# A change to a kernel

A Trainium2 kernel in Tile for eight cores. Each change is traced through the code before it is run; then its result is given, and at the end why.

## The inputs

From the reference program:

~~~python
D_MODEL = 1024
BATCH = 1
SEQ = 512
DEPTH = 2
GRID_W = 64
CTX_LEN = 256
EPS = 1e-6
D_MIX = D_MODEL
A_WIDTH = D_MIX // 4
A_HEADS = 4
A_HEAD_DIM = A_WIDTH // A_HEADS
CHUNK = 128
B_WIDTH = D_MIX // 2
SSM_GROUP = 16
SSM_GROUPS = B_WIDTH // SSM_GROUP
SSM_STATE = 64
C_WIDTH = D_MIX - A_WIDTH - B_WIDTH
POOL_WINDOWS = (2, 4, 8, 16)
POOL_GROUP = C_WIDTH // len(POOL_WINDOWS)
D_IN = 2 * A_WIDTH + B_WIDTH + C_WIDTH
D_FF = ((-(-8 * D_MODEL // 3) + 255) // 256) * 256
kernel_name = "hybrid_gmlp_s5_pool_dit_prefix"
~~~

## The kernel

This version passes the check below. Parts that the changes do not touch are left out, as marked.

~~~python
import math
import ml_dtypes
import numpy as np
import concourse.bass as bass
from concourse import mybir
BF = mybir.dt.bfloat16
F32 = mybir.dt.float32
ALU = mybir.AluOpType
ACT = mybir.ActivationFunctionType
GROUPS = [list(range(8))]
EPS = 1e-6
CORES = ("core_a", "core_b", "hbm")
MAGIC = 12582912.0
TWO_PI = 6.283185
def input_shard_spec():
    return {
        "x": (None, CORES, None),
        "ctx": (None, CORES, None),
        "w_mod": (None, None, CORES),
        "b_mod": (None, CORES),
        "sgu_w": (None, ("core_a", "core_b"), None, None),
        "ssm_lam_re": (None, None, CORES, None),
# ... lines 23 to 30 left out
def _constants():
    bf = ml_dtypes.bfloat16
    ident = np.eye(128, dtype=np.float32)
# ... lines 34 to 36 left out
    wins = (2, 4, 8, 16)
    def pmat(n, w):
        t = np.arange(n)
        lo = np.clip(t - w // 2, 0, n)
        hi = np.clip(t - w // 2 + w, 0, n)
        m = np.zeros((n, n), np.float32)
        for i in range(n):
            m[i, lo[i]:hi[i]] = 1.0 / (hi[i] - lo[i])
        return (m - np.eye(n, dtype=np.float32)).T
# ... lines 46 to 54 left out
    omega = 1.0 / (10000.0 ** (np.arange(quarter, dtype=np.float32) / quarter))
    def enc(n):
        a = np.arange(n, dtype=np.float32)[:, None] * omega
        return np.concatenate([np.sin(a), np.cos(a)], -1).astype(np.float32)
    er = enc(8).reshape(8, 4, 128).transpose(0, 2, 1).copy()
# ... lines 60 to 63 left out
    kv = np.tile(np.arange(96, dtype=np.float32)[None], (128, 1))
    cf = np.concatenate([ec, sign, halfpi, kv, mask], 1).astype(np.float32)
    return cb.astype(bf), pctx.reshape(8, 32, 1024).astype(bf), er, np.ascontiguousarray(cf)
def kernel(tc, ins, outs):
# ... lines 68 to 72 left out
    er_d = nc.inline_tensor(er_np, name="k_er")
    cf_d = nc.inline_tensor(cf_np, name="k_cf")
    V, S, P, T = nc.vector, nc.scalar, nc.gpsimd, nc.tensor
    from contextlib import ExitStack
    es = ExitStack()
    const = es.enter_context(tc.sbuf_pool(name="const", bufs=1))
    wk = es.enter_context(tc.sbuf_pool(name="wk", bufs=1))
    wp = es.enter_context(tc.sbuf_pool(name="wp", bufs=1))
    fw = es.enter_context(tc.sbuf_pool(name="fw", bufs=6))
    ps = es.enter_context(tc.psum_pool(name="ps", bufs=8))
    def bank(name):
        t = ps.tile([128, 512], F32, name=name, tag="bank")
        return t
    def bank_bf(name):
        return ps.tile([128, 1024], BF, name=name, tag="bank")
    NCB = cb_np.shape[1]
    cb = const.tile([128, NCB], BF, name="cb")
    ident = cb[:, 0:128]
    selbase = cb[:, 128:368]
    plat = cb[:, 368:624].rearrange("p (w t) -> p w t", w=4)
    vrow = wk.tile([128, 128], BF, name="vrow")
    V.memset(vrow[:], 0.0)
    D = nc.sync
    chain = []
    def bulk(dst, src):
        q = nc.sync.dma_start(out=dst, in_=src)
        if len(chain) >= 3:
            tc.add_manual_dep(q.ins, chain[-3].name, mybir.DependencyInfo(mybir.DependencyClass.Sync, mybir.DependencyReason.DATA), reason="bulk queue depth")
        chain.append(q.ins)
    lamrow = wk.tile([32, 2, 64], BF, name="lamrow")
    lre = ins["ssm_lam_re"][:, :, :, :].rearrange("l d g p -> (l d g) p")
    lim = ins["ssm_lam_im"][:, :, :, :].rearrange("l d g p -> (l d g) p")
    ldt = wk.tile([128, 16], BF, name="ldt")
    bx = wk.tile([128, 16, 16], BF, name="bx")
    by = wk.tile([128, 16, 16], BF, name="by")
    bre = ins["ssm_b_re"][:, :, :, :, :].rearrange("l d g p h -> p (l d g) h")
    bim = ins["ssm_b_im"][:, :, :, :, :].rearrange("l d g p h -> p (l d g) h")
    crow = wk.tile([64, 4, 2, 64], BF, name="crow")
    crow2 = wk.tile([64, 4, 2, 64], BF, name="crow2")
    cre = ins["ssm_c_re"][:, :, :, :, :].rearrange("l d g h p -> (g h) (l d) p")
    cim = ins["ssm_c_im"][:, :, :, :, :].rearrange("l d g h p -> (g h) (l d) p")
    dsk = wk.tile([16, 8], BF, name="dsk")
    sgub = const.tile([96, 2, 4], BF, name="sgub")
    wmod = [None, None]
    def load_wmod(l):
        v = ins["w_mod"][l].rearrange("(k p) n -> p k n", p=128)
        wmod[l] = []
        for a in range(0, 8, 4):
            t = fw.tile([128, 4, 768], BF, name="wmod", tag="fw")
            bulk(t[:, 0:2], v[:, a:a + 2])
            bulk(t[:, 2:4], v[:, a + 2:a + 4])
            wmod[l].append(t)
    xrow = wk.tile([96, 1024], BF, name="xrow", tag="xrow")
    cf = const.tile([128, 362], F32, name="cf")
    sgw = wk.tile([128, 2, 128], BF, name="sgw")
    er = const.tile([128, 4], F32, name="er")
    pctx = const.tile([96, 4, 8, 32], BF, name="pctx")
    poolw = const.tile([64, 2, 4, 64], BF, name="poolw")
    with nc.allow_non_contiguous_dma(reason="small parameter tables"):
        D.dma_start(out=lamrow[0:16, 0], in_=lre)
        D.dma_start(out=lamrow[16:32, 0], in_=lim)
        S.dma_start(out=vrow[0:8, :], in_=ins["c"][0].rearrange("(a b) -> a b", b=128))
        S.dma_start(out=vrow[8:16, :], in_=ins["c_ctx"][:].rearrange("(a b) -> a b", b=128))
        S.dma_start(out=vrow[16:28, :], in_=ins["b_mod"][:, :].rearrange("l (a b) -> (l a) b", b=128))
        D.dma_start(out=cb[:], in_=cb_d[:, :])
        for n_i, nm in enumerate(("norm_mix_pre", "norm_mix_post", "norm_ffn_pre", "norm_ffn_post")):
            S.dma_start(out=vrow[28 + 16 * n_i:44 + 16 * n_i, :], in_=ins[nm][:, :].rearrange("l (a b) -> (l a) b", b=128))
        S.dma_start(out=vrow[92:100, :], in_=ins["glu_b"][:, :].rearrange("l (a b) -> (l a) b", b=128))
        S.dma_start(out=vrow[100:104, :], in_=ins["pool_scale"][:, :].rearrange("l (a b) -> (l a) b", b=128))
        D.dma_start(out=xrow[0:64, :], in_=ins["x"][0])
        D.dma_start(out=xrow[64:96, :], in_=ins["ctx"][0])
        P.dma_start(out=ldt[:], in_=ins["ssm_log_dt"][:, :, :].rearrange("l d g -> (l d g)").partition_broadcast(128))
        P.dma_start(out=cf[:], in_=cf_d[:, :])
        P.dma_start(out=bx[0:64], in_=bre)
        P.dma_start(out=bx[64:128], in_=bim)
        P.dma_start(out=crow[:, :, 0], in_=cre)
        P.dma_start(out=crow[:, :, 1], in_=cim)
        pid = nc.gpsimd.partition_id()
        P.dma_start(out=er[:], in_=er_d[bass.ds(pid, 1)].rearrange("a p f -> p (a f)"))
        load_wmod(0)
        P.dma_start(out=dsk[:], in_=ins["ssm_d"][:, :, :].rearrange("l g h -> h (l g)"))
        P.dma_start(out=sgw[:], in_=ins["sgu_w"][:, :, :, :].rearrange("l o p q -> p (l o) q"))
# ... lines 155 to 158 left out
        P.dma_start(out=sgub[64:96, 0], in_=ins["sgu_b"][0, :, bass.ds(q4, 32)].rearrange("h t -> t h"))
        P.dma_start(out=pctx[64:96], in_=pctx_d[bass.ds(pid, 1)].rearrange("a p (w r t) -> p (a w) r t", w=4, r=8))
        P.dma_start(out=poolw[:], in_=ins["pool_w"][:, :, :, :].rearrange("l i a b -> a l i b"))
# ... lines 162 to 166 left out
    ones = const.tile([128, 128], BF, name="ones")
    V.memset(ones[:], 1.0)
    epst = const.tile([128, 1], F32, name="epst")
    V.memset(epst[:], EPS)
    dum = const.tile([1, 2], F32, name="dum")
    V.memset(dum[:], 1.0)
    selin = const.tile([64, 4, 240], BF, name="selin")
    selout = const.tile([128, 8, 112], BF, name="selout")
    for g in range(4):
        V.tensor_scalar(selin[:, g], selbase[0:64, :], mask[0:64, g:g + 1], None, ALU.mult)
    for t in range(8):
        V.tensor_scalar(selout[:, t], selbase[:, 64:176], mask[:, t:t + 1], None, ALU.mult)
    def preload(func, dep):
        S.activation(dum[:, 0:1], dep, func, bias=dum[:, 1:2], scale=0.0)
    W = {}
    def load_mix(l):
        win = wp.tile([128, 8, 1280], BF, name="win", tag="win")
        v = ins["w_in"][l].rearrange("(k p) n -> p k n", p=128)
        for lo, hi in ((512, 1024), (0, 512), (1024, 1280)):
            bulk(win[:, 0:4, lo:hi], v[:, 0:4, lo:hi])
            bulk(win[:, 4:8, lo:hi], v[:, 4:8, lo:hi])
        W["win", l] = win
    def load_mix2(l):
        gw = wp.tile([128, 4, 512], BF, name="gluw", tag="gluw")
        bulk(gw[:], ins["glu_w"][l].rearrange("(k p) n -> p k n", p=128))
        W["glu", l] = gw
        wo = wp.tile([128, 8, 1024], BF, name="wout", tag="wout")
        v = ins["w_out"][l].rearrange("(k p) n -> p k n", p=128)
        for a in range(0, 8, 2):
            bulk(wo[:, a:a + 2], v[:, a:a + 2])
        W["out", l] = wo
    FG = [(a, min(4, 22 - a)) for a in range(0, 22, 4)]
    def load_ffn(l):
        vg = ins["ffn_w_gate"][l].rearrange("(k p) n -> p k n", p=128)
        vu = ins["ffn_w_up"][l].rearrange("(k p) n -> p k n", p=128)
        vd = ins["ffn_w_down"][l].rearrange("(k p) n -> p k n", p=128)
        for gi, (a, n) in enumerate(FG):
            g = fw.tile([128, 8, 512], BF, name="fg", tag="fw")
            for h in (0, 4):
                bulk(g[:, h:h + 4, 0:n * 128], vg[:, h:h + 4, a * 128:(a + n) * 128])
            u = fw.tile([128, 8, 512], BF, name="fu", tag="fw")
            for h in (0, 4):
                bulk(u[:, h:h + 4, 0:n * 128], vu[:, h:h + 4, a * 128:(a + n) * 128])
            W["g", l, gi], W["u", l, gi] = g, u
        for gi, (a, n) in enumerate(FG):
            d = fw.tile([128, 4, 1024], BF, name="fd", tag="fw")
            for h in range(0, n, 2):
                bulk(d[:, h:h + 2], vd[:, a + h:a + h + 2])
            W["d", l, gi] = d
    load_mix(0)
    load_wmod(1)
    load_mix2(0)
    pv = bank_bf("pv")
    T.transpose(pv[:, 0:128], vrow[:, :], ident)
    vcol = const.tile([128, 128], F32, name="vcol")
    V.tensor_copy(vcol[:], pv[:, 0:128])
    def gain(n_i, l):
        return vcol[:, 28 + 16 * n_i + 8 * l:36 + 16 * n_i + 8 * l]
    scb = const.tile([128, 8, 2], BF, name="scb")
    S.activation(scb[:].rearrange("p k v -> p v k"), vcol[:, 0:16].rearrange("p (v k) -> p v k", v=2), ACT.Silu)
    px = [bank_bf("px0"), bank_bf("px1")]
    xT = const.tile([128, 8, 96], F32, name="xT")
# ... lines 229 to 236 left out
    MOD = {}
    def modulation(l):
        pm = bank("pm")
        for j in range(6):
            for k in range(8):
                T.matmul(pm[:, 2 * j:2 * j + 2], wmod[l][k // 4][:, k % 4, 128 * j:128 * j + 128], scb[:, k, :], start=(k == 0), stop=(k == 7))
        ms = wk.tile([128, 6, 2], F32, name="ms", tag="ms%d" % l)
        V.tensor_tensor(ms[:], pm[:, 0:12].rearrange("p (j v) -> p j v", v=2),
                        vcol[:, 16 + 6 * l:22 + 6 * l].unsqueeze(2).to_broadcast([128, 6, 2]), ALU.add)
        ma = const.tile([128, 8, 6, 2], F32, name="ma%d" % l)
        with tc.collective(replica_groups=GROUPS, shared_outs=[ma[:]], sems=1) as cc:
            inc = cc.remote_dma_broadcast_einops(ma[:], ms[:], remote_sem=cc.sems[0], repeat="R p j v -> S p R j v")
            cc.wait_inc(cc.sems[0], 16, acquire=[ma[:]])
        mv = ma[:].rearrange("p r j v -> p (r j) v")
        m = const.tile([128, 4, 8, 2], F32, name="mm%d" % l)
        def gb(n_i):
            return gain(n_i, l).unsqueeze(2).to_broadcast([128, 8, 2])
        V.scalar_tensor_tensor(m[:, 0], mv[:, 8:16], 1.0, gb(0), ALU.add, ALU.mult)
        V.tensor_tensor(m[:, 1], mv[:, 16:24], gb(1), ALU.mult)
        V.scalar_tensor_tensor(m[:, 2], mv[:, 32:40], 1.0, gb(2), ALU.add, ALU.mult)
        V.tensor_tensor(m[:, 3], mv[:, 40:48], gb(3), ALU.mult)
        MOD[l] = dict(A1=m[:, 0], B1=mv[:, 0:8], G1=m[:, 1], A2=m[:, 2], B2=mv[:, 24:32], G2=m[:, 3])
    mhalf = const.tile([128, 4], F32, name="mhalf")
    V.memset(mhalf[:], -0.5)
    def rstd_of(sq, nt, after):
        pr_ = bank("pr")
        for k in range(8):
            T.matmul(pr_[:, 0:nt], ones[:], sq[:, k, 0:nt], start=(k == 0), stop=(k == 7))
        r = wk.tile([128, 96], F32, name="rstd", tag="rstd", bufs=2)
        S.activation(r[:, 0:nt], pr_[:, 0:nt], ACT.Sqrt, bias=epst[:], scale=1.0 / 1024.0)
        if after is not None:
            preload(after, r[0:1, 0:1])
        q = wk.tile([128, 96], F32, name="rinv", tag="rinv", bufs=2)
        V.reciprocal(q[:, 0:nt], r[:, 0:nt])
        return q
    def spans(nt):
        return ((0, 0, 64), (1, 64, 96)) if nt > 64 else ((0, 0, 64),)
    def prenorm(l, which, nt, after):
        A, B = MOD[l]["A%d" % which], MOD[l]["B%d" % which]
        sq = wk.tile([128, 8, 96], BF, name="sq", tag="sq")
        for i in (0, 4):
            S.activation(sq[:, i:i + 4, 0:nt], xT[:, i:i + 4, 0:nt], ACT.Square)
        xa = wk.tile([128, 8, 96], F32, name="xa", tag="h1")
        for v, lo, hi in spans(nt):
            V.tensor_tensor(xa[:, :, lo:hi], xT[:, :, lo:hi], A[:, :, v:v + 1].to_broadcast([128, 8, hi - lo]), ALU.mult)
        r = rstd_of(sq, nt, after)
        h = wk.tile([128, 8, 96], BF, name="hT", tag="hT", bufs=2)
        for i in (0, 4):
            V.tensor_tensor(xa[:, i:i + 4, 0:nt], xa[:, i:i + 4, 0:nt], r[:, 0:nt].unsqueeze(1).to_broadcast([128, 4, nt]), ALU.mult)
        for i in (0, 4):
            for v, lo, hi in spans(nt):
                (P if i and v == 0 else V).tensor_tensor(h[:, i:i + 4, lo:hi], xa[:, i:i + 4, lo:hi], B[:, i:i + 4, v:v + 1].to_broadcast([128, 4, hi - lo]), ALU.add)
        return h
    def postnorm(l, which, pa, pb, nt):
        G = MOD[l]["G%d" % which]
        sq = wk.tile([128, 8, 96], BF, name="sq", tag="sq")
        pv_ = [b[:, 0:4 * nt].rearrange("p (k t) -> p k t", k=4) for b in (pa, pb)]
        fg = wk.tile([128, 8, 96], F32, name="fgn", tag="h1")
        for i in range(2):
            S.activation(sq[:, 4 * i:4 * i + 4, 0:nt], pv_[i], ACT.Square)
            for v, lo, hi in spans(nt):
                V.tensor_tensor(fg[:, 4 * i:4 * i + 4, lo:hi], pv_[i][:, :, lo:hi], G[:, 4 * i:4 * i + 4, v:v + 1].to_broadcast([128, 4, hi - lo]), ALU.mult)
        r = rstd_of(sq, nt, None)
        for i in (0, 4):
            V.tensor_tensor(fg[:, i:i + 4, 0:nt], fg[:, i:i + 4, 0:nt], r[:, 0:nt].unsqueeze(1).to_broadcast([128, 4, nt]), ALU.mult)
        for i in (0, 4):
            (P if i else V).tensor_tensor(xT[:, i:i + 4, 0:nt], xT[:, i:i + 4, 0:nt], fg[:, i:i + 4, 0:nt], ALU.add)
    ssm = {}
    def ssm_common():
# ... lines 306 to 312 left out
        lam = wk.tile([128, 32], F32, name="lam")
        V.tensor_copy(lam[:], pl[:, 0:32])
        LR, LI = lam[:, 0:16], lam[:, 16:32]
        dt = wk.tile([128, 16], F32, name="dt")
        S.activation(dt[:], ldt[:], ACT.Exp)
        xr = wk.tile([128, 16], F32, name="xr")
        th = wk.tile([128, 16], F32, name="th")
        tmp = wk.tile([128, 16], F32, name="tmp16")
# ... lines 321 to 325 left out
        jx = wk.tile([128, 9, 16], F32, name="jx")
        jt = wk.tile([128, 9, 16], F32, name="jt")
        jr = wk.tile([128, 9, 16], F32, name="jr")
# ... lines 329 to 333 left out
        mag = wk.tile([128, 9, 16], F32, name="mag")
        S.activation(mag[:], jx[:], ACT.Exp)
        tn = wk.tile([128, 16], F32, name="tn")
        S.activation(tn[:], xr[:], ACT.Tanh, scale=0.5)
        sn = wk.tile([128, 9, 16], F32, name="sn")
        cs = wk.tile([128, 9, 16], F32, name="cs")
# ... lines 340 to 342 left out
        sh = wk.tile([128, 16], F32, name="sh")
        S.activation(sh[:], jt[:, 1], ACT.Sin, scale=TWO_PI / 2)
        pr = const.tile([128, 9, 16], F32, name="pr")
        pi = const.tile([128, 9, 16], F32, name="pi")
        V.tensor_tensor(pr[:], mag[:], cs[:], ALU.mult)
        V.tensor_tensor(pi[:], mag[:], sn[:], ALU.mult)
        em = wk.tile([128, 16], F32, name="em")
# ... lines 350 to 354 left out
        ar = wk.tile([128, 16], F32, name="ar")
        V.scalar_tensor_tensor(ar[:], sh[:], -2.0, em[:], ALU.mult, ALU.add)
        ai = pi[:, 1]
        den = wk.tile([128, 16], F32, name="den")
# ... lines 359 to 362 left out
        qr = wk.tile([128, 16], F32, name="qr")
        qi = wk.tile([128, 16], F32, name="qi")
# ... lines 365 to 372 left out
        byf = wk.tile([128, 16, 16], F32, name="byf")
        V.tensor_scalar(byf[:], by[:], sign, None, ALU.mult)
        def q_b(a):
            return a[:].unsqueeze(2).to_broadcast([128, 16, 16])
        xb = const.tile([128, 16, 16], F32, name="xb")
        yb = const.tile([128, 16, 16], F32, name="yb")
        t1 = wk.tile([128, 16, 16], F32, name="tbq")
# ... lines 380 to 385 left out
        xbb = const.tile([128, 16, 16], BF, name="xbb")
# ... lines 387 to 391 left out
        cx = const.tile([128, 16, 16], F32, name="cx")
        cy = const.tile([128, 16, 16], F32, name="cy")
        V.tensor_scalar(cx[:].rearrange("p a b -> p (a b)"), pc[:, 0:256], sign, None, ALU.mult)
        V.tensor_copy(cy[:].rearrange("p a b -> p (a b)"), pc[:, 256:512])
        th8 = const.tile([128, 16], F32, name="th8")
        V.tensor_copy(th8[:], jt[:, 8])
        dd = const.tile([16, 2, 4, 16], F32, name="dd")
# ... lines 399 to 401 left out
    def ssm_layer(l):
# ... lines 403 to 406 left out
        ga = wk.tile([128, 8, 96], F32, name="ga", tag="ta")
        gr = wk.tile([128, 8, 96], F32, name="gr", tag="tb")
# ... lines 409 to 413 left out
        sin = const.tile([128, 8, 96], F32, name="sin")
        cos = const.tile([128, 8, 96], F32, name="cos")
# ... lines 416 to 418 left out
        rho = const.tile([128, 8, 96], F32, name="rho")
        P.tensor_copy(rho[:], c["rho"][:, 8, i0:i0 + 8].unsqueeze(2).to_broadcast([128, 8, 96]))
        P.memset(rho[:, :, 0:1], 0.0)
        ta = wk.tile([128, 8, 9, 16], F32, name="ta", tag="ta")
        tb = wk.tile([128, 8, 9, 16], F32, name="tb", tag="tb")
        def pw(a, rev):
            v = a[:, 0:8 if rev else 9, i0:i0 + 8].rearrange("p t g -> p g t")
            if rev:
                v = v[:, :, ::-1]
            n = 8 if rev else 9
            return v.unsqueeze(3).to_broadcast([128, 8, n, 16])
        def mid(a, n):
            return a[:, i0:i0 + 8].unsqueeze(2).to_broadcast([128, 8, n, 16])
        pa = const.tile([128, 8, 9, 16], BF, name="pa")
        pj = const.tile([128, 8, 9, 16], BF, name="pj")
        wa = wk.tile([128, 8, 8, 16], BF, name="wa")
        wj = wk.tile([128, 8, 8, 16], BF, name="wj")
        V.tensor_tensor(ta[:, :, 0:8], pw(c["pr"], True), mid(c["xb"], 8), ALU.mult)
        V.tensor_tensor(tb[:, :, 0:8], pw(c["pi"], True), mid(c["yb"], 8), ALU.mult)
        V.tensor_tensor(wa[:], ta[:, :, 0:8], tb[:, :, 0:8], ALU.subtract)
        V.tensor_tensor(ta[:, :, 0:8], pw(c["pr"], True), mid(c["yb"], 8), ALU.mult)
        V.tensor_tensor(tb[:, :, 0:8], pw(c["pi"], True), mid(c["xb"], 8), ALU.mult)
        V.tensor_tensor(wj[:], ta[:, :, 0:8], tb[:, :, 0:8], ALU.add)
        V.tensor_tensor(ta[:], pw(c["pr"], False), mid(c["cx"], 9), ALU.mult)
        V.tensor_tensor(tb[:], pw(c["pi"], False), mid(c["cy"], 9), ALU.mult)
        V.tensor_tensor(pa[:], ta[:], tb[:], ALU.subtract)
        V.tensor_tensor(ta[:], pw(c["pr"], False), mid(c["cy"], 9), ALU.mult)
        V.tensor_tensor(tb[:], pw(c["pi"], False), mid(c["cx"], 9), ALU.mult)
        V.scalar_tensor_tensor(pj[:], ta[:], -1.0, tb[:], ALU.mult, ALU.subtract)
        for d in range(2):
# ... lines 449 to 451 left out
            for g in range(4):
                T.transpose(pt[:, 256 * g:256 * g + 128], wa[:, 4 * d + g].rearrange("p a b -> p (a b)"), ident)
                T.transpose(pt[:, 256 * g + 128:256 * g + 256], wj[:, 4 * d + g].rearrange("p a b -> p (a b)"), ident)
            wt = const.tile([128, 4, 2, 128], BF, name="wt%d" % d)
            S.copy(wt[:].rearrange("p g a c -> p (g a c)"), pt[:, :])
            wl["wt", d] = wt
        kf = wk.tile([16, 4, 240], BF, name="kf", tag="kf")
# ... lines 459 to 471 left out
        M = const.tile([128, 4, 128], BF, name="M%d" % l, tag="M")
# ... lines 473 to 477 left out
        wl["gl"] = const.tile([64, 2, 128], BF, name="gl%d" % l, tag="gl")
        S.copy(wl["gl"][:].rearrange("p a b -> p (a b)"), pg[0:64, 0:256])
        if l == 0:
            for qq in range(4):
                T.transpose(pg[0:32, 256 + 128 * qq:384 + 128 * qq], sgw[:, l, 32 * qq:32 * qq + 32], ident)
            wl["gc"] = const.tile([96, 4, 128], BF, name="gc")
# ... lines 484 to 487 left out
    snd1 = const.tile([64, 8, 96], BF, name="snd1")
    snd2 = const.tile([64, 8, 96], BF, name="snd2")
    vsnd = const.tile([96, 256], BF, name="vsnd")
    ssnd = const.tile([96, 256], BF, name="ssnd")
    psb = const.tile([96, 256], BF, name="psb")
    st = {}
    def part_a(l):
        need_ctx = l == 0
        nt = 96 if need_ctx else 64
        win = W["win", l]
        h = prenorm(l, 1, 96, ACT.Gelu_apprx_tanh)
        pu = [bank("pu0"), bank("pu1")]
        for j in range(4):
            for k in range(8):
                T.matmul(pu[j // 2][:, 96 * (j % 2):96 * (j % 2) + 96], win[:, k, 512 + 128 * j:640 + 128 * j], h[:, k, :], start=(k == 0), stop=(k == 7))
        for i, cp in ((0, V.tensor_copy), (1, S.copy)):
            pv2 = pu[i][:, 0:192].rearrange("p (j t) -> p j t", j=2)
            cp(snd1[:, 4 * i:4 * i + 4:2], pv2[0:64])
            cp(snd1[:, 4 * i + 1:4 * i + 4:2], pv2[64:128])
        rcv1 = const.tile([64, 8, 96], BF, name="rcv1_%d" % l, tag="rcv1_")
        with tc.collective(replica_groups=GROUPS, shared_outs=[rcv1[:]], sems=1) as cc:
            cc.remote_dma_broadcast_einops(rcv1[:], snd1[:], remote_sem=cc.sems[0], rearrange="R p S f -> S p R f")
            cc.wait_inc(cc.sems[0], 16, acquire=[rcv1[:]])
        st[l] = (h, rcv1)
    def part_b(l):
        need_ctx = l == 0
        nt = 96 if need_ctx else 64
        win = W["win", l]
        h, rcv1 = st[l]
        puv2 = bank("puv2")
        for k in range(8):
            T.matmul(puv2[0:nt, :], h[:, k, 0:nt], win[:, k, 0:512], start=(k == 0), stop=(k == 7))
        pp_ = bank("pp")
        for k in range(8):
            T.matmul(pp_[0:nt, 0:256], h[:, k, 0:nt], win[:, k, 1024:1280], start=(k == 0), stop=(k == 7))
        ub = wk.tile([96, 256], BF, name="ub", tag="ub")
        vf = wk.tile([96, 4, 64], F32, name="vf", tag="vf")
        S.activation(vf[0:nt].rearrange("p a b -> p (a b)"), puv2[0:nt, 256:512], ACT.Gelu_apprx_tanh)
        S.activation(ub[0:nt], puv2[0:nt, 0:256], ACT.Gelu_apprx_tanh)
        S.copy(psb[0:nt], pp_[0:nt, 0:256])
        mu = wk.tile([96, 4], F32, name="mu", tag="mu")
        var = wk.tile([96, 4], F32, name="var", tag="var")
        sqv = wk.tile([96, 4, 64], F32, name="sqv", tag="sqv")
        V.tensor_reduce(mu[0:nt], vf[0:nt], mybir.AxisListType.X, ALU.add)
        V.tensor_scalar(mu[0:nt], mu[0:nt], 1.0 / 64, None, ALU.mult)
        V.tensor_tensor(vf[0:nt], vf[0:nt], mu[0:nt].unsqueeze(2).to_broadcast([nt, 4, 64]), ALU.subtract)
        V.tensor_tensor(sqv[0:nt], vf[0:nt], vf[0:nt], ALU.mult)
        V.tensor_reduce(var[0:nt], sqv[0:nt], mybir.AxisListType.X, ALU.add)
        V.tensor_scalar(var[0:nt], var[0:nt], 1.0 / 64, EPS, ALU.mult, ALU.add)
        P.tensor_tensor(var[0:nt], var[0:nt], mhalf[0:nt, 0:4], ALU.pow)
        V.tensor_tensor(vsnd[0:nt].rearrange("p (a b) -> p a b", a=4), vf[0:nt], var[0:nt].unsqueeze(2).to_broadcast([nt, 4, 64]), ALU.mult)
        rcvv = const.tile([96, 8, 32], BF, name="rcvv%d" % l, tag="rcvv")
        outs_ = [rcvv[0:nt]]
        if need_ctx:
            rcvp = wk.tile([96, 8, 256], BF, name="rcvp", tag="act")
            outs_.append(rcvp[64:96])
        with tc.collective(replica_groups=GROUPS, shared_outs=outs_, sems=len(outs_)) as cc:
            cc.remote_dma_broadcast_einops(rcvv[0:nt], vsnd[0:nt].rearrange("p (s c) -> p s c", s=8), remote_sem=cc.sems[0], rearrange="R p S f -> S p R f")
            if need_ctx:
                cc.remote_dma_broadcast_einops(rcvp[64:96], psb[64:96], remote_sem=cc.sems[1], repeat="R p c -> S p R c")
            cc.wait_inc(cc.sems[0], 16, acquire=[rcvv[0:nt]])
            if need_ctx:
                cc.wait_inc(cc.sems[1], 16, acquire=[rcvp[64:96]])
        st[l] = (rcv1, rcvv, rcvp if need_ctx else None, ub)
    def part_c(l):
        need_ctx = l == 0
        nt = 96 if need_ctx else 64
# ... lines 555 to 561 left out
        U = wk.tile([128, 4, 96], BF, name="U", tag="U")
# ... lines 563 to 579 left out
        Z = []
        for d in range(2):
            zt = wk.tile([128, 3, 384], F32, name="zt%d" % d, tag="t" + "ab"[d])
# ... lines 583 to 588 left out
        for d in range(2):
            za, zb, G, cosf, sinf = Z[d]
            V.tensor_tensor_scan(G, wl["rho", d].rearrange("p g k -> p (g k)"), za, 0.0, ALU.mult, ALU.add)
            pc_ = wk.tile([128, 4, 96], BF, name="pc_", tag="pc%d" % d)
            ps_ = wk.tile([128, 4, 96], BF, name="ps_", tag="ps%d" % d)
# ... lines 594 to 596 left out
        py = bank("py")
# ... lines 598 to 606 left out
        gy = wk.tile([128, 4, 96], BF, name="gy", tag="gy")
        S.activation(gy[:].rearrange("p g k -> p (g k)"), py[:, 0:384], ACT.Gelu_apprx_tanh)
        po = [bank("po0"), bank("po1")]
        for t in range(8):
            o = po[t // 4][0:64, 96 * (t % 4):96 * (t % 4) + 96]
            for g in range(4):
                T.matmul(o, selout[:, t, 48 - 16 * g:112 - 16 * g], gy[:, g, :], start=(g == 0), stop=(g == 3))
        for i, cp in ((0, V.tensor_copy), (1, S.copy)):
            src = po[i][0:64, 0:384].rearrange("p (t c) -> p t c", t=4)
            dst = snd2[:].rearrange("p r (k t) -> p t r k", t=8)[:, 4 * i:4 * i + 4]
            cp(dst[:, :, :, 0:8], src[:, :, 32:96].rearrange("p t (r k) -> p t r k", r=8))
            if need_ctx:
                cp(dst[:, :, :, 8:12], src[:, :, 0:32].rearrange("p t (r k) -> p t r k", r=8))
        rcv2 = const.tile([64, 8, 96], BF, name="rcv2_%d" % l, tag="rcv2_")
# ... lines 621 to 635 left out
        rcvs = const.tile([96, 8, 32], BF, name="rcvs%d" % l, tag="rcvs")
        with tc.collective(replica_groups=GROUPS, shared_outs=[rcvs[0:nt]], sems=1) as cc:
            cc.remote_dma_broadcast_einops(rcvs[0:nt], ssnd[0:nt].rearrange("p (s c) -> p s c", s=8), remote_sem=cc.sems[0], rearrange="R p S f -> S p R f")
            cc.wait_inc(cc.sems[0], 16, acquire=[rcvs[0:nt]])
        with tc.collective(replica_groups=GROUPS, shared_outs=[rcv2[:]], sems=1) as cc:
            cc.remote_dma_broadcast_einops(rcv2[:], snd2[:], remote_sem=cc.sems[0], rearrange="R p S f -> S p R f")
            cc.wait_inc(cc.sems[0], 16, acquire=[rcv2[:]])
        ag = wk.tile([96, 4, 64], F32, name="ag", tag="vf")
        V.tensor_tensor(ag[0:nt], rcvs[0:nt].rearrange("p r c -> p (r c)").rearrange("p (a b) -> p a b", a=4),
                        sgub[0:nt, l].unsqueeze(2).to_broadcast([nt, 4, 64]), ALU.add)
        am = wk.tile([96, 256], BF, name="am", tag="am")
        V.tensor_tensor(am[0:nt], ag[0:nt].rearrange("p a b -> p (a b)"), ub[0:nt], ALU.mult)
        mT = wk.tile([128, 8, 96], BF, name="mT", tag="mT")
# ... lines 649 to 659 left out
        db = wk.tile([64, 4, 96], BF, name="db", tag="db")
# ... lines 661 to 668 left out
        gT = wk.tile([128, 4, 96], BF, name="gT", tag="gT")
# ... lines 670 to 675 left out
        hb = wk.tile([128, 4], F32, name="hb", tag="hb")
        V.tensor_scalar(hb[:], vcol[:, 92 + 4 * l:96 + 4 * l], 0.5, None, ALU.mult)
        gt2 = wk.tile([128, 2, 4, 96], F32, name="gt2", tag="h1")
# ... lines 679 to 684 left out
        pw = [bank("pw0"), bank("pw1")]
# ... lines 686 to 689 left out
    def ffn(l):
        nt = 96 if l == 0 else 64
        h2 = prenorm(l, 2, nt, ACT.Silu)
        act = wk.tile([128, 22, 96], BF, name="act", tag="act")
        for gi, (a, n) in enumerate(FG):
            pgt = bank("pgt")
            pup = bank("pup")
            for dst, w in ((pgt, W["g", l, gi]), (pup, W["u", l, gi])):
                for f in range(n):
                    for k in range(8):
                        T.matmul(dst[:, nt * f:nt * f + nt], w[:, k, 128 * f:128 * f + 128], h2[:, k, 0:nt], start=(k == 0), stop=(k == 7))
            sg = wk.tile([128, 4, 96], F32, name="sg", tag="sg", bufs=2)
            q = S.activation(sg[:, 0:n, 0:nt], pgt[:, 0:n * nt].rearrange("p (f t) -> p f t", t=nt), ACT.Silu)
            if gi == 0:
                st["anchor"] = [q.ins]
            q = V.tensor_tensor(act[:, a:a + n, 0:nt], pup[:, 0:n * nt].rearrange("p (f t) -> p f t", t=nt), sg[:, 0:n, 0:nt], ALU.mult)
            if gi == 0:
                st["anchor"].append(q.ins)
        preload(ACT.Sqrt, sg[0:1, 0, 0:1])
        pf = [bank("pf0"), bank("pf1")]
        for m in range(8):
            for gi, (a, n) in enumerate(FG):
                for f in range(n):
                    T.matmul(pf[m // 4][:, nt * (m % 4):nt * (m % 4) + nt], W["d", l, gi][:, f, 128 * m:128 * m + 128], act[:, a + f, 0:nt],
                             start=(a + f == 0), stop=(a + f == 21))
        postnorm(l, 2, pf[0], pf[1], nt)
    load_ffn(0)
    load_mix(1)
    load_mix2(1)
    load_ffn(1)
    part_a(0)
    ssm_layer(0)
    part_b(0)
# ... lines 723 to 725 left out
    with tc.issue_after(st["anchor"][0]), tc.issue_after(st["anchor"][1]):
# ... lines 727 to 731 left out
    xb16 = wk.tile([128, 8, 64], BF, name="xb16", tag="sq")
# ... lines 733 to 736 left out
    orow = wk.tile([64, 1024], BF, name="orow", tag="xrow")
    V.tensor_copy(orow[:], pxo[0:64, :])
    oall = wp.tile([64, 8, 1024], BF, name="oall", tag="wout")
    with tc.collective(replica_groups=GROUPS, shared_outs=[oall[:]], sems=1) as cc:
        cc.remote_dma_broadcast_einops(oall[:], orow[:], remote_sem=cc.sems[0], repeat="R p c -> S p R c")
        cc.wait_inc(cc.sems[0], 16, acquire=[oall[:]])
    ov = out[0].rearrange("(r p) c -> p r c", p=64)
    for r in range(0, 8, 2):
# ... lines 745 to 747 left out
~~~

## The check

Each version is built for the chip and then run in the instruction-level simulator with its race detector on. The run must end, and the outputs must be finite and agree with the reference within bounds. A version can fail by a data race, a semaphore race, a deadlock, NaN or inf, wrong values, a read of memory that it has not written, or a refusal by the build. The simulator fills memory that was never written with NaN and refuses most reads of bytes that still belong to an earlier tile. Tile gives a tile its slot at its first write; tiles of one tag take their slots in the order in which the code first writes them, while other ready work may be reordered; a deadlock over slots is found when the kernel is built.

## Change 1, to the kernel above

~~~diff
--- before.py
+++ after.py
@@ -18,6 +18,9 @@
         "ctx": (None, CORES, None),
         "w_mod": (None, None, CORES),
         "b_mod": (None, CORES),
+        "ffn_w_gate": (None, None, "hbm"),
+        "ffn_w_up": (None, None, "hbm"),
+        "ffn_w_down": (None, "hbm", None),
         "sgu_w": (None, ("core_a", "core_b"), None, None),
         "ssm_lam_re": (None, None, CORES, None),
         "ssm_lam_im": (None, None, CORES, None),
@@ -78,7 +81,7 @@
     const = es.enter_context(tc.sbuf_pool(name="const", bufs=1))
     wk = es.enter_context(tc.sbuf_pool(name="wk", bufs=1))
     wp = es.enter_context(tc.sbuf_pool(name="wp", bufs=1))
-    fw = es.enter_context(tc.sbuf_pool(name="fw", bufs=6))
+    fw = es.enter_context(tc.sbuf_pool(name="fw", bufs=8))
     ps = es.enter_context(tc.psum_pool(name="ps", bufs=8))
     def bank(name):
         t = ps.tile([128, 512], F32, name=name, tag="bank")
@@ -91,7 +94,9 @@
     selbase = cb[:, 128:368]
     plat = cb[:, 368:624].rearrange("p (w t) -> p w t", w=4)
     vrow = wk.tile([128, 128], BF, name="vrow")
+    crw = wk.tile([32, 128], BF, name="crw")
     V.memset(vrow[:], 0.0)
+    V.memset(crw[:], 0.0)
     D = nc.sync
     chain = []
     def bulk(dst, src):
@@ -108,7 +113,7 @@
     bre = ins["ssm_b_re"][:, :, :, :, :].rearrange("l d g p h -> p (l d g) h")
     bim = ins["ssm_b_im"][:, :, :, :, :].rearrange("l d g p h -> p (l d g) h")
     crow = wk.tile([64, 4, 2, 64], BF, name="crow")
-    crow2 = wk.tile([64, 4, 2, 64], BF, name="crow2")
+    crow2 = wk.tile([64, 4, 2, 64], BF, name="crow2", tag="kf")
     cre = ins["ssm_c_re"][:, :, :, :, :].rearrange("l d g h p -> (g h) (l d) p")
     cim = ins["ssm_c_im"][:, :, :, :, :].rearrange("l d g h p -> (g h) (l d) p")
     dsk = wk.tile([16, 8], BF, name="dsk")
@@ -129,27 +134,27 @@
     pctx = const.tile([96, 4, 8, 32], BF, name="pctx")
     poolw = const.tile([64, 2, 4, 64], BF, name="poolw")
     with nc.allow_non_contiguous_dma(reason="small parameter tables"):
-        D.dma_start(out=lamrow[0:16, 0], in_=lre)
-        D.dma_start(out=lamrow[16:32, 0], in_=lim)
-        S.dma_start(out=vrow[0:8, :], in_=ins["c"][0].rearrange("(a b) -> a b", b=128))
-        S.dma_start(out=vrow[8:16, :], in_=ins["c_ctx"][:].rearrange("(a b) -> a b", b=128))
-        S.dma_start(out=vrow[16:28, :], in_=ins["b_mod"][:, :].rearrange("l (a b) -> (l a) b", b=128))
         D.dma_start(out=cb[:], in_=cb_d[:, :])
+        S.dma_start(out=crw[0:8, :], in_=ins["c"][0].rearrange("(a b) -> a b", b=128))
+        S.dma_start(out=crw[8:16, :], in_=ins["c_ctx"][:].rearrange("(a b) -> a b", b=128))
+        S.dma_start(out=crw[16:28, :], in_=ins["b_mod"][:, :].rearrange("l (a b) -> (l a) b", b=128))
+        load_wmod(0)
+        S.dma_start(out=xrow[0:64, :], in_=ins["x"][0])
+        S.dma_start(out=xrow[64:96, :], in_=ins["ctx"][0])
+        S.dma_start(out=lamrow[0:16, 0], in_=lre)
+        S.dma_start(out=lamrow[16:32, 0], in_=lim)
         for n_i, nm in enumerate(("norm_mix_pre", "norm_mix_post", "norm_ffn_pre", "norm_ffn_post")):
             S.dma_start(out=vrow[28 + 16 * n_i:44 + 16 * n_i, :], in_=ins[nm][:, :].rearrange("l (a b) -> (l a) b", b=128))
         S.dma_start(out=vrow[92:100, :], in_=ins["glu_b"][:, :].rearrange("l (a b) -> (l a) b", b=128))
         S.dma_start(out=vrow[100:104, :], in_=ins["pool_scale"][:, :].rearrange("l (a b) -> (l a) b", b=128))
-        D.dma_start(out=xrow[0:64, :], in_=ins["x"][0])
-        D.dma_start(out=xrow[64:96, :], in_=ins["ctx"][0])
+        pid = nc.gpsimd.partition_id()
         P.dma_start(out=ldt[:], in_=ins["ssm_log_dt"][:, :, :].rearrange("l d g -> (l d g)").partition_broadcast(128))
         P.dma_start(out=cf[:], in_=cf_d[:, :])
+        P.dma_start(out=er[:], in_=er_d[bass.ds(pid, 1)].rearrange("a p f -> p (a f)"))
         P.dma_start(out=bx[0:64], in_=bre)
         P.dma_start(out=bx[64:128], in_=bim)
         P.dma_start(out=crow[:, :, 0], in_=cre)
         P.dma_start(out=crow[:, :, 1], in_=cim)
-        pid = nc.gpsimd.partition_id()
-        P.dma_start(out=er[:], in_=er_d[bass.ds(pid, 1)].rearrange("a p f -> p (a f)"))
-        load_wmod(0)
         P.dma_start(out=dsk[:], in_=ins["ssm_d"][:, :, :].rearrange("l g h -> h (l g)"))
         P.dma_start(out=sgw[:], in_=ins["sgu_w"][:, :, :, :].rearrange("l o p q -> p (l o) q"))
         q2 = nc.gpsimd.snap((pid % 2) * 64)
@@ -186,16 +191,17 @@
             bulk(win[:, 0:4, lo:hi], v[:, 0:4, lo:hi])
             bulk(win[:, 4:8, lo:hi], v[:, 4:8, lo:hi])
         W["win", l] = win
-    def load_mix2(l):
+    def load_glu(l):
         gw = wp.tile([128, 4, 512], BF, name="gluw", tag="gluw")
         bulk(gw[:], ins["glu_w"][l].rearrange("(k p) n -> p k n", p=128))
         W["glu", l] = gw
+    def load_out(l):
         wo = wp.tile([128, 8, 1024], BF, name="wout", tag="wout")
         v = ins["w_out"][l].rearrange("(k p) n -> p k n", p=128)
         for a in range(0, 8, 2):
             bulk(wo[:, a:a + 2], v[:, a:a + 2])
         W["out", l] = wo
-    FG = [(a, min(4, 22 - a)) for a in range(0, 22, 4)]
+    FG = [(a, min(4, 11 - a)) for a in range(0, 11, 4)]
     def load_ffn(l):
         vg = ins["ffn_w_gate"][l].rearrange("(k p) n -> p k n", p=128)
         vu = ins["ffn_w_up"][l].rearrange("(k p) n -> p k n", p=128)
@@ -208,22 +214,30 @@
             for h in (0, 4):
                 bulk(u[:, h:h + 4, 0:n * 128], vu[:, h:h + 4, a * 128:(a + n) * 128])
             W["g", l, gi], W["u", l, gi] = g, u
+        if l == 1:
+            load_out(1)
         for gi, (a, n) in enumerate(FG):
             d = fw.tile([128, 4, 1024], BF, name="fd", tag="fw")
             for h in range(0, n, 2):
-                bulk(d[:, h:h + 2], vd[:, a + h:a + h + 2])
+                e = min(h + 2, n)
+                bulk(d[:, h:e], vd[:, a + h:a + e])
             W["d", l, gi] = d
     load_mix(0)
     load_wmod(1)
-    load_mix2(0)
+    load_glu(0)
+    load_out(0)
     pv = bank_bf("pv")
+    T.transpose(pv[:, 0:32], crw[:, :], ident[0:32, 0:32])
+    ccol = const.tile([128, 32], F32, name="ccol")
+    V.tensor_copy(ccol[:], pv[:, 0:32])
+    pv = bank_bf("pv2")
     T.transpose(pv[:, 0:128], vrow[:, :], ident)
     vcol = const.tile([128, 128], F32, name="vcol")
     V.tensor_copy(vcol[:], pv[:, 0:128])
     def gain(n_i, l):
         return vcol[:, 28 + 16 * n_i + 8 * l:36 + 16 * n_i + 8 * l]
     scb = const.tile([128, 8, 2], BF, name="scb")
-    S.activation(scb[:].rearrange("p k v -> p v k"), vcol[:, 0:16].rearrange("p (v k) -> p v k", v=2), ACT.Silu)
+    S.activation(scb[:].rearrange("p k v -> p v k"), ccol[:, 0:16].rearrange("p (v k) -> p v k", v=2), ACT.Silu)
     px = [bank_bf("px0"), bank_bf("px1")]
     xT = const.tile([128, 8, 96], F32, name="xT")
     for hf in range(2):
@@ -242,7 +256,7 @@
                 T.matmul(pm[:, 2 * j:2 * j + 2], wmod[l][k // 4][:, k % 4, 128 * j:128 * j + 128], scb[:, k, :], start=(k == 0), stop=(k == 7))
         ms = wk.tile([128, 6, 2], F32, name="ms", tag="ms%d" % l)
         V.tensor_tensor(ms[:], pm[:, 0:12].rearrange("p (j v) -> p j v", v=2),
-                        vcol[:, 16 + 6 * l:22 + 6 * l].unsqueeze(2).to_broadcast([128, 6, 2]), ALU.add)
+                        ccol[:, 16 + 6 * l:22 + 6 * l].unsqueeze(2).to_broadcast([128, 6, 2]), ALU.add)
         ma = const.tile([128, 8, 6, 2], F32, name="ma%d" % l)
         with tc.collective(replica_groups=GROUPS, shared_outs=[ma[:]], sems=1) as cc:
             inc = cc.remote_dma_broadcast_einops(ma[:], ms[:], remote_sem=cc.sems[0], repeat="R p j v -> S p R j v")
@@ -280,13 +294,14 @@
         for v, lo, hi in spans(nt):
             V.tensor_tensor(xa[:, :, lo:hi], xT[:, :, lo:hi], A[:, :, v:v + 1].to_broadcast([128, 8, hi - lo]), ALU.mult)
         r = rstd_of(sq, nt, after)
-        h = wk.tile([128, 8, 96], BF, name="hT", tag="hT", bufs=2)
+        hfl = wk.tile([128, 768], BF, name="hT", tag="hT", bufs=2)
+        h = hfl[:, 0:8 * nt].rearrange("p (k t) -> p k t", k=8)
         for i in (0, 4):
             V.tensor_tensor(xa[:, i:i + 4, 0:nt], xa[:, i:i + 4, 0:nt], r[:, 0:nt].unsqueeze(1).to_broadcast([128, 4, nt]), ALU.mult)
         for i in (0, 4):
             for v, lo, hi in spans(nt):
                 (P if i and v == 0 else V).tensor_tensor(h[:, i:i + 4, lo:hi], xa[:, i:i + 4, lo:hi], B[:, i:i + 4, v:v + 1].to_broadcast([128, 4, hi - lo]), ALU.add)
-        return h
+        return h, hfl
     def postnorm(l, which, pa, pb, nt):
         G = MOD[l]["G%d" % which]
         sq = wk.tile([128, 8, 96], BF, name="sq", tag="sq")
@@ -370,13 +385,13 @@
         V.tensor_tensor(tmp[:], ar[:], LI, ALU.mult)
         V.tensor_tensor(qi[:], qi[:], tmp[:], ALU.subtract)
         V.tensor_tensor(qi[:], qi[:], den[:], ALU.mult)
-        byf = wk.tile([128, 16, 16], F32, name="byf")
+        byf = wk.tile([128, 16, 16], F32, name="byf", tag="vf")
         V.tensor_scalar(byf[:], by[:], sign, None, ALU.mult)
         def q_b(a):
             return a[:].unsqueeze(2).to_broadcast([128, 16, 16])
         xb = const.tile([128, 16, 16], F32, name="xb")
         yb = const.tile([128, 16, 16], F32, name="yb")
-        t1 = wk.tile([128, 16, 16], F32, name="tbq")
+        t1 = wk.tile([128, 16, 16], F32, name="tbq", tag="sqv")
         V.tensor_tensor(xb[:], bx[:], q_b(qr), ALU.mult)
         V.tensor_tensor(t1[:], byf[:], q_b(qi), ALU.mult)
         V.tensor_tensor(xb[:], xb[:], t1[:], ALU.subtract)
@@ -416,6 +431,8 @@
         S.activation(sin[:], arg[:], ACT.Sin, scale=TWO_PI)
         S.activation(rnd[:], arg[:], ACT.Abs)
         S.activation(cos[:], rnd[:], ACT.Sin, scale=-TWO_PI, bias=halfpi)
+        if l == 0:
+            preload(ACT.Gelu_apprx_tanh, cos[0:1, 0, 0:1])
         rho = const.tile([128, 8, 96], F32, name="rho")
         P.tensor_copy(rho[:], c["rho"][:, 8, i0:i0 + 8].unsqueeze(2).to_broadcast([128, 8, 96]))
         P.memset(rho[:, :, 0:1], 0.0)
@@ -432,28 +449,25 @@
         pa = const.tile([128, 8, 9, 16], BF, name="pa")
         pj = const.tile([128, 8, 9, 16], BF, name="pj")
         wa = wk.tile([128, 8, 8, 16], BF, name="wa")
-        wj = wk.tile([128, 8, 8, 16], BF, name="wj")
         V.tensor_tensor(ta[:, :, 0:8], pw(c["pr"], True), mid(c["xb"], 8), ALU.mult)
         V.tensor_tensor(tb[:, :, 0:8], pw(c["pi"], True), mid(c["yb"], 8), ALU.mult)
         V.tensor_tensor(wa[:], ta[:, :, 0:8], tb[:, :, 0:8], ALU.subtract)
-        V.tensor_tensor(ta[:, :, 0:8], pw(c["pr"], True), mid(c["yb"], 8), ALU.mult)
-        V.tensor_tensor(tb[:, :, 0:8], pw(c["pi"], True), mid(c["xb"], 8), ALU.mult)
-        V.tensor_tensor(wj[:], ta[:, :, 0:8], tb[:, :, 0:8], ALU.add)
         V.tensor_tensor(ta[:], pw(c["pr"], False), mid(c["cx"], 9), ALU.mult)
         V.tensor_tensor(tb[:], pw(c["pi"], False), mid(c["cy"], 9), ALU.mult)
         V.tensor_tensor(pa[:], ta[:], tb[:], ALU.subtract)
-        V.tensor_tensor(ta[:], pw(c["pr"], False), mid(c["cy"], 9), ALU.mult)
-        V.tensor_tensor(tb[:], pw(c["pi"], False), mid(c["cx"], 9), ALU.mult)
-        V.scalar_tensor_tensor(pj[:], ta[:], -1.0, tb[:], ALU.mult, ALU.subtract)
+        V.tensor_copy(pj[0:64], pa[64:128])
+        V.tensor_scalar(pj[64:128], pa[0:64], -1.0, None, ALU.mult)
         for d in range(2):
             wl["pa", d], wl["pj", d] = pa[:, 4 * d:4 * d + 4], pj[:, 4 * d:4 * d + 4]
             wl["sin", d], wl["cos", d], wl["rho", d] = [x[:, 4 * d:4 * d + 4] for x in (sin, cos, rho)]
             pt = bank_bf("ptw")
             for g in range(4):
-                T.transpose(pt[:, 256 * g:256 * g + 128], wa[:, 4 * d + g].rearrange("p a b -> p (a b)"), ident)
-                T.transpose(pt[:, 256 * g + 128:256 * g + 256], wj[:, 4 * d + g].rearrange("p a b -> p (a b)"), ident)
+                T.transpose(pt[:, 128 * g:128 * g + 128], wa[:, 4 * d + g].rearrange("p a b -> p (a b)"), ident)
             wt = const.tile([128, 4, 2, 128], BF, name="wt%d" % d)
-            S.copy(wt[:].rearrange("p g a c -> p (g a c)"), pt[:, :])
+            pg_ = pt[:, 0:512].rearrange("p (g c) -> p g c", g=4)
+            S.copy(wt[:, :, 0, :], pg_)
+            S.copy(wt[:, :, 1, 0:64], pg_[:, :, 64:128])
+            S.mul(wt[:, :, 1, 64:128], pg_[:, :, 0:64], -1.0)
             wl["wt", d] = wt
         kf = wk.tile([16, 4, 240], BF, name="kf", tag="kf")
         for g in range(4):
@@ -495,7 +509,7 @@
         need_ctx = l == 0
         nt = 96 if need_ctx else 64
         win = W["win", l]
-        h = prenorm(l, 1, 96, ACT.Gelu_apprx_tanh)
+        h, _ = prenorm(l, 1, 96, ACT.Gelu_apprx_tanh if l else None)
         pu = [bank("pu0"), bank("pu1")]
         for j in range(4):
             for k in range(8):
@@ -606,18 +620,6 @@
                 T.matmul(y[:, 32:96], w, pcs[1][a][:, g, 31:95][:, ::-1], start=False, stop=(a == 1), skip_group_check=True)
         gy = wk.tile([128, 4, 96], BF, name="gy", tag="gy")
         S.activation(gy[:].rearrange("p g k -> p (g k)"), py[:, 0:384], ACT.Gelu_apprx_tanh)
-        po = [bank("po0"), bank("po1")]
-        for t in range(8):
-            o = po[t // 4][0:64, 96 * (t % 4):96 * (t % 4) + 96]
-            for g in range(4):
-                T.matmul(o, selout[:, t, 48 - 16 * g:112 - 16 * g], gy[:, g, :], start=(g == 0), stop=(g == 3))
-        for i, cp in ((0, V.tensor_copy), (1, S.copy)):
-            src = po[i][0:64, 0:384].rearrange("p (t c) -> p t c", t=4)
-            dst = snd2[:].rearrange("p r (k t) -> p t r k", t=8)[:, 4 * i:4 * i + 4]
-            cp(dst[:, :, :, 0:8], src[:, :, 32:96].rearrange("p t (r k) -> p t r k", r=8))
-            if need_ctx:
-                cp(dst[:, :, :, 8:12], src[:, :, 0:32].rearrange("p t (r k) -> p t r k", r=8))
-        rcv2 = const.tile([64, 8, 96], BF, name="rcv2_%d" % l, tag="rcv2_")
         pgl = bank("pgl")
         for s in range(8):
             c_, hf = s // 2, s % 2
@@ -637,6 +639,18 @@
         with tc.collective(replica_groups=GROUPS, shared_outs=[rcvs[0:nt]], sems=1) as cc:
             cc.remote_dma_broadcast_einops(rcvs[0:nt], ssnd[0:nt].rearrange("p (s c) -> p s c", s=8), remote_sem=cc.sems[0], rearrange="R p S f -> S p R f")
             cc.wait_inc(cc.sems[0], 16, acquire=[rcvs[0:nt]])
+        po = [bank("po0"), bank("po1")]
+        for t in range(8):
+            o = po[t // 4][0:64, 96 * (t % 4):96 * (t % 4) + 96]
+            for g in range(4):
+                T.matmul(o, selout[:, t, 48 - 16 * g:112 - 16 * g], gy[:, g, :], start=(g == 0), stop=(g == 3))
+        for i, cp in ((0, V.tensor_copy), (1, S.copy)):
+            src = po[i][0:64, 0:384].rearrange("p (t c) -> p t c", t=4)
+            dst = snd2[:].rearrange("p r (k t) -> p t r k", t=8)[:, 4 * i:4 * i + 4]
+            cp(dst[:, :, :, 0:8], src[:, :, 32:96].rearrange("p t (r k) -> p t r k", r=8))
+            if need_ctx:
+                cp(dst[:, :, :, 8:12], src[:, :, 0:32].rearrange("p t (r k) -> p t r k", r=8))
+        rcv2 = const.tile([64, 8, 96], BF, name="rcv2_%d" % l, tag="rcv2_")
         with tc.collective(replica_groups=GROUPS, shared_outs=[rcv2[:]], sems=1) as cc:
             cc.remote_dma_broadcast_einops(rcv2[:], snd2[:], remote_sem=cc.sems[0], rearrange="R p S f -> S p R f")
             cc.wait_inc(cc.sems[0], 16, acquire=[rcv2[:]])
@@ -687,42 +701,69 @@
             for k in range(8):
                 T.matmul(pw[m // 4][:, nt * (m % 4):nt * (m % 4) + nt], W["out", l][:, k, 128 * m:128 * m + 128], mT[:, k, 0:nt], start=(k == 0), stop=(k == 7))
         postnorm(l, 1, pw[0], pw[1], nt)
+    vpid = nc.vector.partition_id()
+    mate = nc.s_assert_within(nc.vector.snap(vpid + 1 - 2 * (vpid % 2)), 0, 7)
     def ffn(l):
         nt = 96 if l == 0 else 64
-        h2 = prenorm(l, 2, nt, ACT.Silu)
-        act = wk.tile([128, 22, 96], BF, name="act", tag="act")
-        for gi, (a, n) in enumerate(FG):
-            pgt = bank("pgt")
-            pup = bank("pup")
-            for dst, w in ((pgt, W["g", l, gi]), (pup, W["u", l, gi])):
-                for f in range(n):
-                    for k in range(8):
-                        T.matmul(dst[:, nt * f:nt * f + nt], w[:, k, 128 * f:128 * f + 128], h2[:, k, 0:nt], start=(k == 0), stop=(k == 7))
-            sg = wk.tile([128, 4, 96], F32, name="sg", tag="sg", bufs=2)
-            q = S.activation(sg[:, 0:n, 0:nt], pgt[:, 0:n * nt].rearrange("p (f t) -> p f t", t=nt), ACT.Silu)
-            if gi == 0:
-                st["anchor"] = [q.ins]
-            q = V.tensor_tensor(act[:, a:a + n, 0:nt], pup[:, 0:n * nt].rearrange("p (f t) -> p f t", t=nt), sg[:, 0:n, 0:nt], ALU.mult)
-            if gi == 0:
-                st["anchor"].append(q.ins)
+        h2, hfl = prenorm(l, 2, nt, ACT.Silu)
+        rxt = wp.tile([128, 8, 768], BF, name="rxh", tag="wout")
+        rx = rxt[:].rearrange("p r f -> p (r f)")[:, 0:64 * nt].rearrange("p (r f) -> p r f", r=8)
+        with tc.collective(replica_groups=GROUPS, shared_outs=[rx], sems=1) as cc:
+            cc.remote_dma_broadcast_einops(rx, hfl[:, 0:8 * nt], remote_sem=cc.sems[0], repeat="R p f -> S p R f")
+            cc.wait_inc(cc.sems[0], 16, acquire=[rx])
+        hm = wk.tile([128, 8, nt], BF, name="hm", tag="hm")
+        act = wk.tile([128, 2, 11, nt], BF, name="act", tag="act")
+        for ph in range(2):
+            if ph:
+                V.tensor_copy(hm[:].rearrange("p k t -> p (k t)"), rx[:, bass.ds(mate, 1), :].rearrange("p a f -> p (a f)"))
+            hh = hm if ph else h2
+            for gi, (a, n) in enumerate(FG):
+                pgt = bank("pgt")
+                pup = bank("pup")
+                for dst, w in ((pgt, W["g", l, gi]), (pup, W["u", l, gi])):
+                    for f in range(n):
+                        for k in range(8):
+                            T.matmul(dst[:, nt * f:nt * f + nt], w[:, k, 128 * f:128 * f + 128], hh[:, k, :], start=(k == 0), stop=(k == 7))
+                sg = wk.tile([128, 4, 96], F32, name="sg", tag="sg", bufs=2)
+                q = S.activation(sg[:, 0:n, 0:nt], pgt[:, 0:n * nt].rearrange("p (f t) -> p f t", t=nt), ACT.Silu)
+                q2_ = V.tensor_tensor(act[:, ph, a:a + n, :], pup[:, 0:n * nt].rearrange("p (f t) -> p f t", t=nt), sg[:, 0:n, 0:nt], ALU.mult)
+                if gi == 0 and ph == 0:
+                    st["anchor"] = [q.ins, q2_.ins]
         preload(ACT.Sqrt, sg[0:1, 0, 0:1])
+        def down(dst, m, ph):
+            for a in range(11):
+                T.matmul(dst[:, nt * (m % 4):nt * (m % 4) + nt], W["d", l, a // 4][:, a % 4, 128 * m:128 * m + 128], act[:, ph, a, :],
+                         start=(a == 0 and m % 4 == 0), stop=(a == 10 and (ph == 1)), skip_group_check=True)
+        rpt = wp.tile([128, 2, 8, 384], BF, name="rxp", tag="wout")
+        rp = rpt[:].rearrange("p i r f -> p (i r f)")[:, 0:64 * nt].rearrange("p (i r f) -> p i r f", i=2, r=8)
+        psnd = wk.tile([128, 2, 4 * nt], BF, name="psnd", tag="mT")
+        with tc.collective(replica_groups=GROUPS, shared_outs=[rp], sems=2) as cc:
+            for i in range(2):
+                pm_ = bank("pfm%d" % i)
+                for m in range(4):
+                    down(pm_, 4 * i + m, 1)
+                (S.copy, V.tensor_copy)[i](psnd[:, i], pm_[:, 0:4 * nt])
+                cc.remote_dma_broadcast_einops(rp[:, i], psnd[:, i], remote_sem=cc.sems[i], repeat="R p f -> S p R f")
+            for i in range(2):
+                cc.wait_inc(cc.sems[i], 16, acquire=[rp[:, i]])
         pf = [bank("pf0"), bank("pf1")]
         for m in range(8):
-            for gi, (a, n) in enumerate(FG):
-                for f in range(n):
-                    T.matmul(pf[m // 4][:, nt * (m % 4):nt * (m % 4) + nt], W["d", l, gi][:, f, 128 * m:128 * m + 128], act[:, a + f, 0:nt],
-                             start=(a + f == 0), stop=(a + f == 21))
+            down(pf[m // 4], m, 0)
+        for i in range(2):
+            rm = wk.tile([128, 4 * nt], BF, name="rm", tag="rm", bufs=2)
+            V.tensor_copy(rm[:], rp[:, i, bass.ds(mate, 1), :].rearrange("p a f -> p (a f)"))
+            T.matmul(pf[i][:, 0:4 * nt], ident, rm[:], start=False, stop=True, skip_group_check=True)
         postnorm(l, 2, pf[0], pf[1], nt)
     load_ffn(0)
     load_mix(1)
-    load_mix2(1)
-    load_ffn(1)
+    load_glu(1)
     part_a(0)
+    part_b(0)
     ssm_layer(0)
-    part_b(0)
     modulation(1)
     part_c(0)
     ffn(0)
+    load_ffn(1)
     with tc.issue_after(st["anchor"][0]), tc.issue_after(st["anchor"][1]):
         ssm_layer(1)
     part_a(1)
~~~

### Trace

1. Hunks in order.
 - Spec: `ffn_w_gate/up` split on columns and `ffn_w_down` on rows over "hbm".
 - `fw` goes from 6 to 8 slots.
 - New `crw`; `crow2` moves to tag "kf".
 - Prologue DMAs are reordered and moved between queues.
 - `load_mix2` splits into `load_glu` and `load_out`; `FG` covers 11 blocks; `load_out(1)` sits inside `load_ffn(1)`.
 - New `ccol`; `h` becomes a compact view of `hfl`.
 - `byf`/`tbq` take tags "vf"/"sqv"; one preload is added.
 - `wj` is removed; `pj` and the second half of `wt` are derived.
 - The `po` block moves below the `rcvs` collective.
 - `ffn` is rewritten around two exchanges on tag "wout", with `hm`, `psnd` (tag "mT"), `rm` and a `mate` register.
 - `part_b(0)` precedes `ssm_layer(0)`; `load_ffn(1)` follows `ffn(0)`.

2. Shard sizes. D_FF = ((2731+255)//256)·256 = 2816 = 22 blocks of 128. "hbm" has size 2, since `sgu_w` gives four heads to `core_a` × `core_b`. Each core holds 1408 = 11 blocks. `FG` = (0,4),(4,4),(8,3). Last `fd` tile: `e = min(h + 2, n)` gives h=0 → 0:2 and h=2 → 2:3, source blocks 8..10. `down` reads `a // 4`, `a % 4`; a=10 gives tile 2, column 2, which is loaded.

3. Is `mate` the core with the other half? "hbm" is the last axis of CORES, and `q2` uses `pid % 2` similarly. `vpid + 1 - 2*(vpid % 2)` gives 0→1, 1→0, 7→6. Each core computes its own tokens (ph 0) and the mate's tokens (ph 1) with its own half. `rp[:, i, mate]` holds what the mate computed from this core's tokens. The two partials together cover 22 blocks.

4. Are `h2` and `rx` laid out alike? `h = hfl[:, 0:8 * nt]` is dense (k t). The send takes the same 8·nt elements; `hm` is [128,8,nt], filled flat. For nt=96, `rx` is 64·96 = 6144 elements, all of `rxt`; for nt=64, 4096. `rp` has 2·8·4·nt = 64·nt. `part_a` calls prenorm with 96 in both layers, so `h[:, k, 0:nt]` in `part_b` stays in range.

5. PSUM accumulation in `down`. `start=(a == 0 and m % 4 == 0)`: m=0, a=0 clears the written bits of the whole bank. For m=1, 2, 3 with a=0, bits in their columns are clear, so they overwrite and set them; a=1..10 add. The Trainium skill's PSUM page names this idiom: one first flag per bank and disjoint columns. Could m=1, a=0 be issued before m=0, a=0? Both write one bank of one tile, and Tile keeps two such TensorE instructions in queue order as traced, so the earlier one is issued first. For m=4, `m % 4 == 0` opens the second bank. The identity matmul then writes 4·nt = 384 columns with `start=False`; all have bits set, so it adds. `psnd` is laid out nt·(m%4)+t, as `pf` is. It overlaps every group of its bank and follows them all. `rm` and `ident` are both bf16 in SBUF, which suits TensorE.

6. Slots of "wout" (one slot). First writes in code order: wout0, rxh0, rxp0, wout1, rxh1, rxp1, oall. Would wout1 block ffn(0)? No: `load_ffn(1)` now follows `ffn(0)`. rxh0 waits for `part_c(0)`'s output matmuls. rxp0 waits for the ph 1 copy into `hm`, which needs only rxh0 and precedes it. wout1 waits for the `rm` copies; `part_c(1)` reads it before rxh1. Across cores, each collective's readiness depends on local progress through earlier collectives, and every core runs the same order.

7. Slots of "fw" (8). wm0a, wm0b, wm1a, wm1b, g0, u0, g1, u1 fill eight; g2 and u2 take the wmod0 slots, d0 and d1 the wmod1 slots after `modulation(1)`. d2, the 13th, needs g0, whose last reader is ph 1, gi=0. That reader needs h2, rx, g0 and nothing later on the sync queue. win1 and gluw1 queue behind d2, but their readers start after ffn(0). In layer 1, six g/u tiles, then `load_out(1)`, then d0' and d1' make eight; d2' waits for a slot freed in ffn(1) ph 1. wout1 is ahead of d2' on the queue, so `part_c(1)` is not starved. The three-deep bulk chain points only backwards. No cycle results.

8. `pj` and `wt` algebra. Is pj = (pa lower, −pa upper)? The needed signs follow from complex arithmetic: sign = (+1, −1), cx = (cr, −ci), cy = (ci, cr). Then pa = (pr·cr − pi·ci, −pr·ci − pi·cr), and the old pj = −pr·cy − pi·cx = (−pr·ci − pi·cr, −pr·cr + pi·ci). This matches both halves. With xb = (Re, Im), yb = (Im, −Re), old wj = (wa lower, −wa upper); after transposition that is columns 64:128 and negated 0:64, as the three S instructions write. The sign table and `yb` lines are left out; byf's use agrees with this convention. Copies from partitions 64..127 to 0..63 have aligned starts and one input, like `cp(snd1..., pv2[64:128])`.

9. `crw`/`ccol`: rows 0:8, 8:16, 16:28, the rest zero by memset. Transposing [32,128] with a 32×32 identity gives [128,32]. `ccol[:, 16+6l:22+6l]` and 0:16 use the same indices as before. vrow rows 0..27 are zero by memset and gains start at 28, so nothing unwritten is transposed.

10. Shared wk tags. `crow2` 1024 B under kf 1920 B; byf 1024 B with vf; tbq with sqv; psnd 1536 B equals mT; rcvp 4096 B under act 4224 B. `part_b` reads only h and win, so moving it ahead of `ssm_layer(0)` breaks no name; byf and vf each end inside their own function. psnd follows `part_c`'s mT readers. The use of `crow2` itself is left out.

11. Moved `po` block: gy is written before it, snd2 is written before the rcv2 collective, and rcv2 is created before that collective. `pid` is now defined before the `er` DMA. `mate` is read on the vector engine, which owns the register; both reads stay inside 8 rows. `anchor` is set at ph 0, gi 0, ahead of `issue_after`. The new preload reads cos after its write.

12. Space. Growth is 16384 (fw) + 1536 (hm) + 1536 (rm) + 256 + 128 = 19840 B. Savings: crow2, byf and tbq 3072 and wj 2048, 5120 B. Printed tiles come to roughly 50212 (const) + 40960 (wp) + 65536 (fw) + 53344 (wk) = 210052 B, against about 212992 B usable per the Trainium skill's SBUF page. Tiles in left-out lines of `ssm_common` and `ssm_layer` cannot be counted, so the total cannot be formed; the margin is thin, and this stays open as a risk.

13. Weighing. No printed line yields a fault. The riskiest new access is the remote write into "wout", which held output weights; `shared_outs=[rx]` makes it the slot's next tile, after the `W["out", l]` readers, and `cc.wait_inc(cc.sems[0], 16, acquire=[rx])` covers the `hm` copy. The partial sums close by step 5. The remaining doubt is space. The forecast is a pass.

Verdict before the run: it passes the check (chance of passing: 80 in 100).

### Result

The version passed the check.

## Why change 1 passed

A near version deadlocked:

~~~text
concourse.bass_interp.DeadlockException: Deadlock detected!
Tile fd_444 (needed by I-445, InstDMACopy from kernel.py::103) is waiting for a slot of tag 'fw' of pool 'fw' (bufs=8); all of that tag's slots are held by fd_438, fd_441, fg_420, fg_426, fg_432, fu_423, fu_429, fu_435.
If the tiles on a line above must be live at the same time, raise bufs= for their tag or give some of them another tag.
Core 0, ins I-449, InstDMACopy from kernel.py::103 deadlocked waiting for instruction I-445, InstDMACopy from kernel.py::103 to complete in instruction I-449
[cut]
~~~

From that version to this one:

~~~diff
--- before.py
+++ after.py
@@ -758,5 +758,4 @@
     load_mix(1)
     load_glu(1)
-    load_ffn(1)
     part_a(0)
     part_b(0)
@@ -765,4 +764,5 @@
     part_c(0)
     ffn(0)
+    load_ffn(1)
     with tc.issue_after(st["anchor"][0]), tc.issue_after(st["anchor"][1]):
         ssm_layer(1)
~~~

Deciding rule, from the settled Tile behaviour: tiles of one tag are first written in code order. "wout" has one slot (`wp`, bufs=1).

The easiest break is `load_out(1)` inside `load_ffn(1)`. Its place right after `ffn(0)` gives the order wout0, rxh0, rxp0, wout1. The 13th "fw" tile, layer 0's last `fd`, needs layer 0's first `fg` released. That tile's last reader is ph 1, which needs `hm`, copied from `rx`; that copy waits for the count that `cc.wait_inc(cc.sems[0], 16, acquire=[rx])` declares. rxh0 needs only wout0's readers, in `part_c(0)`, so it arrives.

In the near version `load_ffn(1)` stood before `part_a(0)`, so wout1 preceded rxh0. wout1 is released by `part_c(1)`, which follows `ffn(0)`, so ph 1 could never get `rx`. The message shows fd_444 waiting while three `fg`, three `fu` and two `fd` hold all 8 slots, and I-449 waiting for I-445. These are likely layer 0's tiles: the ids step evenly by 3 with no wout tile between fu_435 and fd_438. The message names only "fw"; the "wout" link is read from the code. The deadlock gives no program for a chip.

The trace in hindsight. The forecast was right. Step 6 decided it: "`load_ffn(1)` now follows `ffn(0)`"; step 7's counts hold (13th tile, freed by ph 1). Step 10 "`part_b` reads only h and win" is false: it also reads `mhalf`, and unpacks `rcv1`; both are written earlier, so the move stays sound. Step 5's "4·nt = 384 columns" is true of layer 0 only: in layer 1, where nt is 64, the identity matmul writes 256 columns, and the argument about the written bits is the same. Step 12's const 50212 and wk 53344 recount to 50340 and 53376, with `cb` at its printed 624 columns; the total is 210212, not 210052, still below 212992. The pass settles the space doubt for the build. Step 8 rests on a sign table and `yb` lines left out; step 10 leaves `crow2`'s use unseen. The pass shows no wrong value from either on these inputs.

To carry over. When an exchange buffer is put on a single-slot tag shared with prefetched weights, list that tag's first writes in code order across layers, and check that no later layer's weight tile precedes a buffer which the current layer needs to release its own slots.
